# A change to a kernel

A Trainium2 kernel in raw Bass. Each change is traced through the code before it is run; then its result is given, and at the end why.

## The inputs

From the reference program:

~~~python
D_MODEL = 1024
BATCH = 1
SEQ = 512
DEPTH = 2
CTX_LEN = 256
GRID_W = 64
HEAD_DIM = 64
N_MIXERS = 4
GROUP_WIDTH = D_MODEL // N_MIXERS
GROUP_HEADS = GROUP_WIDTH // HEAD_DIM
Q_BLOCK = 128
MLA_NOPE = HEAD_DIM
MLA_ROPE = HEAD_DIM // 2
MLA_V = HEAD_DIM
MLA_KV_RANK = D_MODEL // 8
SWA_KV_HEADS = GROUP_HEADS // 2
SWA_WINDOW = 128
SWA_BLOCK = 128
NA_KH = 8
NA_KW = 16
NA_QB_W = 16
NA_KB_W = NA_QB_W + NA_KW
RET_CHUNK = 128
PEER_HEADS = 8
PEER_NKEYS = 128
PEER_EXPERTS = PEER_NKEYS * PEER_NKEYS
PEER_TOPK = 16
PEER_DKEY = 256
PEER_TOKEN_BLOCK = 128
ADA_CHUNKS = 6
ROPE_BASE = 10000.0
EPS = 1e-6
NEG_INF = -1e30
IN_SPLITS = (
    GROUP_HEADS * (MLA_NOPE + MLA_ROPE),
    MLA_KV_RANK,
    MLA_ROPE,
    GROUP_HEADS * HEAD_DIM,
    SWA_KV_HEADS * HEAD_DIM,
    SWA_KV_HEADS * HEAD_DIM,
    GROUP_WIDTH,
    GROUP_WIDTH,
    GROUP_WIDTH,
    GROUP_WIDTH,
    GROUP_WIDTH,
    GROUP_WIDTH,
    GROUP_WIDTH,
    GROUP_WIDTH,
)
def setup_inputs(seed: int = 0) -> dict:
    key = jax.random.key(seed)
    ks = jax.random.split(key, 26)
    f32 = jnp.float32
    L, D, H = DEPTH, D_MODEL, GROUP_HEADS
    nrm = lambda k, shape, s: jax.random.normal(k, shape, f32) * s
    gain = lambda k, shape: 1.0 + 0.02 * jax.random.normal(k, shape, f32)
    decay0 = jnp.asarray(np.log(2.0 ** (5 + np.arange(H)) - 1.0), f32)
    return {
        "x": nrm(ks[0], (BATCH, SEQ, D), 1.0),
        "c": nrm(ks[1], (BATCH, D), 1.0),
        "ctx": nrm(ks[2], (BATCH, CTX_LEN, D), 1.0),
        "c_ctx": nrm(ks[3], (D,), 1.0),
        "ada_w": nrm(ks[4], (L, D, ADA_CHUNKS * D), 0.5 * D ** -0.5),
        "ada_b": nrm(ks[5], (L, ADA_CHUNKS * D), 0.01),
        "norm_mix_g": gain(ks[6], (L, D)),
        "w_in": nrm(ks[7], (L, D, IN_WIDTH), D ** -0.5),
        "mla_kv_norm_g": gain(ks[8], (L, MLA_KV_RANK)),
        "mla_w_ukv": nrm(ks[9], (L, MLA_KV_RANK, H * (MLA_NOPE + MLA_V)), MLA_KV_RANK ** -0.5),
        "swa_sink": nrm(ks[10], (L, H), 0.5),
        "na_rpb": nrm(ks[11], (L, H, 2 * NA_KH - 1, 2 * NA_KW - 1), 0.1),
        "ret_decay_f": decay0 + nrm(ks[12], (L, H), 0.1),
        "ret_decay_b": decay0 + nrm(ks[13], (L, H), 0.1),
        "ret_gn_f": gain(ks[14], (L, GROUP_WIDTH)),
        "ret_gn_b": gain(ks[15], (L, GROUP_WIDTH)),
        "mix_beta": gain(ks[16], (L, D)),
        "w_out": nrm(ks[17], (L, D, D), D ** -0.5),
        "norm_ffn_g": gain(ks[18], (L, D)),
        "peer_wq": nrm(ks[19], (L, D, PEER_HEADS * PEER_DKEY), D ** -0.5),
        "peer_k1": nrm(ks[20], (L, PEER_NKEYS, PEER_DKEY // 2), (PEER_DKEY // 2) ** -0.5),
        "peer_k2": nrm(ks[21], (L, PEER_NKEYS, PEER_DKEY // 2), (PEER_DKEY // 2) ** -0.5),
        "peer_u": nrm(ks[22], (L, PEER_EXPERTS, D), D ** -0.5),
        "peer_v": nrm(ks[23], (L, PEER_EXPERTS, D), 0.5),
        "final_norm_g": gain(ks[24], (D,)),
    }
def setup_inputs(seed=0):
    import zlib
    import numpy as np
    out = dict(_drawn_inputs(seed))
    spreads = {}
    factors = {'ada_b': 2.798,
     'norm_mix_g': 4.054,
     'mla_kv_norm_g': 8.0,
     'swa_sink': 8.0,
     'na_rpb': 8.0,
     'ret_gn_f': 7.492,
     'ret_gn_b': 7.307,
     'mix_beta': 5.813,
     'norm_ffn_g': 24.704,
     'final_norm_g': 8.216}
    for name, (base, spread) in spreads.items():
        noise = np.random.default_rng([zlib.crc32(name.encode()), seed]).standard_normal(out[name].shape)
        drawn = base * np.exp(spread * noise) if base else spread * noise
        out[name] = jnp.asarray(drawn.astype(out[name].dtype))
    for name, factor in factors.items():
        out[name] = (out[name] * factor).astype(out[name].dtype)
    return out
~~~

## The kernel

This version passes the check below. Parts that the changes do not touch are left out, as marked.

~~~python
from contextlib import ExitStack
import numpy as np
import concourse.bass as bass
from concourse import mybir
F32 = mybir.dt.float32
U32 = mybir.dt.uint32
ALU = mybir.AluOpType
ACT = mybir.ActivationFunctionType
AX = mybir.AxisListType.X
P = 128
D = 1024
KD = D // P
LAYERS = 2
NCTX, NLAT = 256, 512
TILES = (NCTX + NLAT) // P
CT = NCTX // P
TOK = NCTX + NLAT
HEADS, HD = 4, 64
GW = HEADS * HD
MLA_QK = 96
GRID = 64
ROWS = NLAT // GRID
# ... lines 23 to 26 left out
CH = 512
GROUP_K = 4
WRING = 3
ADA_CHUNKS = 6 * D // CH
# ... lines 31 to 33 left out
MOD_BETWEEN = ((4, 5, 6), (7,), (8,), (9,), (10,), (11,))
PH, NKEYS, TOPK = 8, 128, 16
SLOTS = PH * TOPK
EXPERTS = NKEYS * NKEYS
EPS = 1e-6
NEG = -1e30
MLA_SCALE = float(MLA_QK) ** -0.5
CHOOSE_FROM = 6
CHOOSE_EVERY = 2
CHOOSE_STEPS = 23
GATES_AT = 54
# ... lines 45 to 51 stand in the diff
    first = np.clip(np.arange(4) * 16 - 8, 0, GRID - 16)
    return [int(v) for v in np.minimum(first, GRID - 32)]
def na_mask():
    out = np.zeros((4, P, ROWS, 32), np.float32)
    p = np.arange(P)
    for j, cb in enumerate(col_starts()):
        q = 16 * j + 8 * (p // HD) + p % 8
        cs = np.clip(q - 8, 0, GRID - 16)[:, None]
        k = cb + np.arange(32)[None, :]
        ok = (k >= cs) & (k < cs + 16)
        out[j] = np.where(ok, 0.0, NEG)[:, None, :]
    return out.reshape(4, P, ROWS, 4, 8).transpose(0, 1, 3, 2, 4).reshape(4, P, 256)
def constants():
# ... lines 65 to 67 left out
    pos = np.zeros((P, 2, P), np.float32)
    pos[:, 0], pos[:, 1] = i + 1, P - i
# ... lines 70 to 72 left out
    tok = np.arange(NLAT)
    grid = np.stack([tok // GRID, tok % GRID], -1).astype(np.float32)
    def rope(dim):
# ... lines 76 to 79 left out
        return both.reshape(NLAT // P, P, 4 * quarter).transpose(1, 0, 2)
    return {
        "c_ident": np.eye(P, dtype=np.float32),
        "c_ret": ret.reshape(P, 4 * P),
        "c_pos": np.concatenate([pos.reshape(P, 2 * P), kpos], 1),
# ... lines 85 to 100 left out
def attention_items(kind, layer):
    items = []
    for t in range(CT if layer == LAYERS - 1 else 0, TILES):
        for h in range(HEADS):
            if t < CT:
                spans = [(0, NCTX)]
            elif kind == "mla":
                spans = [(0, TOK)]
            elif kind == "swa":
                lo, hi = max(t - 1, CT), min(t + 2, TILES)
                spans = [(0, NCTX), (lo * P, (hi - lo) * P)]
            else:
                spans = [(0, NCTX), (NCTX + ROWS * col_starts()[t - CT], 256)]
            items.append((t, h, spans))
    return items
def first_layer_counts():
    c = {}
    for value, names in (
        (TILES, "c0 c0r c1 c1r c4 c4e c5 c5d c5e ckn ckr cks kd qe qt rke rkt sqe sqt u vme vmm "
                "ge gx gr gv oc inner osq pfb rg rm ro ry rye ryt stg xa xf"),
        (PH * TILES, "istg"),
        (2 * TILES, "op og xo"),
        (4, "c2 c2e c3 c3e"),
        (HEADS, "kn kne qd qdt"),
        (1, "cd cke ckq ckt dabs dex dln kr krc kre krr krt krz kte lg kd8 st"),
        (2 * HEADS, "dt dtm"),
        (4 * PH, "fq fqe fs fse"),
        (ADA_CHUNKS, "mpp mpc mps mrow"),
        (4 * HEADS, "nb"),
        (16 * 2, "nt rtab gt gt2"),
        (16 * 8, "small"),
        (TILES - CT, "rope rop2"),
# ... lines 133 to 142 stand in the diff
    for r in range(UVRING):
        c[f"uv{r}"] = 16 * TILES * slot_uses(r)
    return c
def slot_uses(r):
    return (SLOTS - 1 - r) // UVRING + 1
def groups(layer):
    tiles = list(range((0, CT)[layer], TILES))
    return tiles[:FIRST_GROUP[layer]], tiles[FIRST_GROUP[layer]:]
def query_done(j):
    return next(q for q in range(REST_PAIRS) if KD * 2 * PH * (q + 1) // REST_PAIRS >= KD * (j + 1))
def keys_at(j):
# ... lines 154 to 163 left out
def build(nc, a, out):
    ctx = ExitStack()
    with ctx:
# ... lines 167 to 169 left out
        def S(name):
            if name not in sems:
                sems[name] = ctx.enter_context(nc.semaphore(name))
            return sems[name]
        xs = sb("xs", [P, TILES, D])
        hT = sb("hT", [P, KD, TOK])
        yT = sb("yT", [P, KD, TOK])
        wring = sb("wring", [P, WRING, GROUP_K, CH])
# ... lines 178 to 195 left out
        ps = ctx.enter_context(nc.psum_tensor("ps", [P, 8, 512], F32))
        def view(at, shape, dt=None):
            n = int(np.prod(shape))
            assert at + n <= X_WORDS, (at, shape)
            v = X[:, at:at + n]
            if dt is not None:
                v = v.bitcast(dt)
            if len(shape) == 2:
                v = v.rearrange("p (a b) -> p a b", b=shape[1])
            elif len(shape) == 3:
                v = v.rearrange("p (a b c) -> p a b c", b=shape[1], c=shape[2])
            elif len(shape) == 4:
                v = v.rearrange("p (a b c d) -> p a b c d", b=shape[1], c=shape[2], d=shape[3])
            return v
        K = 256
        cX = view(100 * K, [KD, 2])
        cE = view(100 * K + 32, [KD, 2])
        pick = ones[:, 2:4]
        qm = view(0, [HEADS, TOK]); km = view(12 * K, [HEADS, TOK]); vm = view(24 * K, [TILES, GW])
        sq = view(30 * K, [2, TOK]); sk = view(36 * K, [1, TOK]); vs = view(39 * K, [TILES, P])
        nq = view(42 * K, [2, TOK]); nk = view(48 * K, [2, TOK]); vn = view(54 * K, [9, GW])
        nbias = view(63 * K, [2, 256]); rpbt = view(65 * K, [HEADS, ROWS, NA_PITCH]); nmask = view(71 * K, [4, 256])
        pr = view(75 * K, [2, TOK]); pT = view(81 * K, [2, TOK])
        prow = view(87 * K, [3, CH]); yr = view(93 * K, [2, GW])
        ckvT = view(63 * K, [TOK]); ckv = view(66 * K, [TILES, P])
        rq = view(0, [2, TOK]); rk = view(6 * K, [2, TOK]); rkr = view(12 * K, [TILES, GW])
        rv = view(18 * K, [TILES, GW]); gate = view(24 * K, [TILES, 2 * GW])
        qd = view(42 * K, [2, 2, TOK]); dt_ = view(54 * K, [2, HEADS, P]); rtab = view(58 * K, [4, P])
        st = view(60 * K, [TILES, 4, P]); qdt = view(72 * K, [2, 2, P])
        kd = view(75 * K, [TILES, 2, GW]); pfb = view(75 * K, [2, 2, HEADS * P])
        on = view(87 * K, [3, 2 * GW]); osq = view(93 * K, [2 * GW]); gn = view(40 * K, [2 * GW])
        gates = view(42 * K, [2, D]); hrow = view(62 * K, [2, D]); junk = view(70 * K, [D])
        mrow = view(87 * K, [2, CH]); adab = view(91 * K, [2, CH])
# ... lines 229 to 250 stand in the diff
        adot = small[:, 0:SLOTS]; agel = small[:, SLOTS:2 * SLOTS]
        gstage = small[:, 2 * SLOTS:3 * SLOTS]; istage = small[:, 3 * SLOTS:4 * SLOTS].bitcast(U32)
        top = small[:, 4 * SLOTS:5 * SLOTS].rearrange("p (h k) -> p h k", k=TOPK)
        gx = small[:, 5 * SLOTS:7 * SLOTS].rearrange("p (a b) -> p a b", b=SLOTS)
        istage_2 = small[:, 7 * SLOTS:8 * SLOTS].bitcast(U32)
        istages = (istage, istage_2)
        def by_columns(g):
            return wring[:, g % WRING, :, :].rearrange("p a b -> p (a b)").rearrange("p (k n) -> p k n", n=CH // 2)
        counts = first_layer_counts()
        def B(name, layer):
            return counts[name] if layer else 0
        scores_d = nc.dram_tensor("scores", (TILES, P, 2 * PH, NKEYS), F32, kind="Internal").ap()
        mods = nc.dram_tensor("mods", (LAYERS, 2, 6 * D), F32, kind="Internal").ap()
        block = ctx.enter_context(nc.Block())
        LAST = LAYERS - 1
        first_out = [0, CT]
        @block.sync
        def _(sp):
            sp.dma_start(cE, a["c"]).then_inc(S("c_in"), 16)
            done, halves = [], [0]
            def send(L, w, col, name, count, split):
                for half in range(2):
                    g = len(done)
                    if g >= WRING:
                        sp.wait_ge(S(done[g - WRING][0]), done[g - WRING][1])
                    w3 = w.rearrange("(k p) n -> p k n", p=P)
                    if split:
                        sp.dma_start(wring[:, g % WRING, :, :], w3[:, half * GROUP_K:(half + 1) * GROUP_K, col:col + CH]).then_inc(S(f"w{g % WRING}"), 16)
                    else:
                        c0 = col + half * CH // 2
                        sp.dma_start(by_columns(g), w3[:, :, c0:c0 + CH // 2]).then_inc(S(f"w{g % WRING}"), 16)
# ... lines 282 to 289 left out
            sp.dma_start(ident[:, :], a["c_ident"]).then_inc(S("id_in"), 16)
            sp.dma_start(xs[:, 0:CT, :], a["ctx"].rearrange("(t p) d -> p t d", p=P)).then_inc(S("in"), 16)
            sp.dma_start(xs[:, CT:TILES, :], a["x"].rearrange("(t p) d -> p t d", p=P)).then_inc(S("in"), 16)
            sp.dma_start(swam[:, :, :], a["c_swa"].rearrange("p (a b) -> p a b", b=P)).then_inc(S("in"), 16)
            sp.dma_start(ptab[:, :], a["c_pos"]).then_inc(S("in"), 16)
            sp.dma_start(rope16[:, :, :, :, :].rearrange("p a b c d -> p (a b c d)"), a["c_rope16"]).then_inc(S("in"), 16)
            sp.dma_start(rope32[:, :, :, :, :].rearrange("p a b c d -> p (a b c d)"), a["c_rope32"]).then_inc(S("in"), 16)
            sp.dma_start(iota[:, :], a["c_iota"]).then_inc(S("in"), 16)
            for c in range(1, ADA_CHUNKS):
                send(0, a["ada_w"][0], c * CH, "mpp", c + 1, True)
            for L in range(LAYERS):
                made = TILES - first_out[L]
                stream = [(a["w_in"][L], col, name, count, split) for col, name, count, split in (
                    (C_QCKV, "c0", TILES, True), (C_SWA, "c1", TILES, True), (C_NAQK, "c2", 4, False),
                    (C_NAV_RQ, "c3", 4, False), (C_RKV, "c4", TILES, True), (C_GATE, "c5", made, True))]
                after = {}
                if L < LAST:
                    mod = [(L + 1, a["ada_w"][L + 1], c * CH, "mpp", c + 1, True) for c in range(ADA_CHUNKS)]
                    after = {len(stream) - 1: mod[:MOD_EARLY[1]], len(stream): mod[MOD_EARLY[1]:MOD_EARLY[2]], len(stream) + 1: mod[MOD_EARLY[2]:]}
                stream += [(a["w_out"][L], c * CH, "op", (c + 1) * made, True) for c in range(2)]
                stream += [(a["peer_wq"][L], c * CH, "fq", 4 * (c + 1), False) for c in range(4)]
                for i, chunk in enumerate(stream):
                    send(L, *chunk)
                    for m in after.get(i, ()):
# ... lines 314 to 324 stand in the diff
                    send(L, a["peer_wq"][L], c * CH, "fq", 2 * PH + 4 * (c + 1), False)
                load_scores(rest, 2 if len(first) > 1 else 1)
            for t in range(TILES - CT):
                sp.wait_ge(S("fin"), t + 1)
                sp.dma_start(out[t * P:(t + 1) * P, :], xs[:, CT + t, :]).then_inc(S("out"), 16)
            sp.wait_ge(S("out"), 16 * (TILES - CT))
        @block.tensor
        def _(pe):
            wg = [0]
            def take(n=2):
# ... lines 335 to 341 left out
            def rows_chunk(L, tiles, ready, between=None, ctx_from=0, free=None):
                for half in range(2):
                    g = take(1)
                    for kk in range(GROUP_K):
                        k = half * GROUP_K + kk
                        for i, t in enumerate(tiles):
                            if k == 0 and free:
                                pe.wait_ge(free[0], free[1] + i + 1)
                            c0 = ctx_from if L == LAST and t < CT else 0
                            m = pe.matmul(ps[:, t, c0:CH], hT_or_y[0][:, k, t * P:(t + 1) * P],
                                          wring[:, g % WRING, kk, c0:CH], start=(k == 0), stop=(k == KD - 1))
# ... lines 353 to 360 left out
            for L in range(LAYERS):
# ... lines 362 to 404 left out
                pe.wait_ge(S("mrow"), B("mrow", L) + ADA_CHUNKS)
                pe.wait_ge(S("n_hT"), nb_(0, L) + TILES)
                pe.wait_ge(S("small"), B("small", L) + 16 * 8)
# ... lines 408 to 563 left out
                for v in range(9):
                    if v >= 2:
                        pe.wait_ge(S("vne"), B("vne", L) + v - 1)
                    first = v * P if v < CT else NCTX + HD * (v - CT)
# ... lines 568 to 642 left out
                if L < LAST:
# ... lines 644 to 647 left out
                norm_transposes(1, tiles, lambda i, t: h2[:, t, :],
                                None if L == LAST else lambda i: modulation(L + 1, MOD_BEFORE_FFN[i]))
                pe.wait_ge(S("n_hT"), nb_(1, L) + len(tiles))
                first, rest = groups(L)
                wq = [None]
                def query(group, n_, j, k):
                    c0, N = group[0] * P, len(group) * P
                    if k == 0:
                        if j % 2 == 0:
                            wq[0] = take(1)
                        if n_ or j >= 2:
                            pe.wait_ge(S("fqe"), B("fqe", L) + 2 * PH * n_ + j - 1)
# ... lines 660 to 663 left out
                def key_scores(group, n_, j):
                    pe.wait_ge(S("fqe"), B("fqe", L) + 2 * PH * n_ + j + 1)
                    if n_ or j >= 2:
                        pe.wait_ge(S("fse"), B("fse", L) + 2 * PH * n_ + j - 1)
                    for i in range(len(group)):
                        m = pe.matmul(ps[:, 6 + j % 2, i * P:(i + 1) * P], qTb[:, j % 2, i * P:(i + 1) * P], keysT[:, j % 2, :],
                                      start=True, stop=True)
                    m.then_inc(S("fs"), 1)
                for j in range(2 * PH):
                    for k in range(KD):
                        query(first, 0, j, k)
                    if j:
# ... lines 676 to 682 stand in the diff
                        for h in range(2):
                            v0 = uvr[:, s % UVRING, D + 512 * h:D + 512 * h + 512]
                            v1 = uvr[:, (s + 1) % UVRING, D + 512 * h:D + 512 * h + 512]
                            ends = dict(start=(s == 0), stop=(s == SLOTS - 2))
                            pe.matmul(ps[0:HD, h, :], dg(slice(0, HD), s), v0[0:HD], **ends)
                            pe.matmul(ps[HD:P, 2 + h, :], dg(slice(HD, P), s), v0[HD:P], **ends)
                            pe.matmul(ps[HD:P, h, :], dg(slice(0, HD), s + 1), v1[0:HD], **ends)
                            m = pe.matmul(ps[0:HD, 2 + h, :], dg(slice(HD, P), s + 1), v1[HD:P], **ends)
                        m.then_inc(S("em"), 1)
                        if i == len(first) - 1:
                            for j in range(2 * PH):
                                if keys_at(j) == q:
                                    key_scores(rest, 1, j)
                            blocks = KD * 2 * PH
# ... lines 697 to 699 left out
        def _(act):
# ... lines 701 to 703 left out
            def last_squares(t):
                i = t - CT
                act.wait_ge(S("xf"), B("xf", LAST) + (i + 1 if t == TILES - 1 else TILES - 1 - CT))
                nc.scalar.activation(gjunk, xs[:, t, :], ACT.Square, accum_out=stat[:, 0, t:t + 1]).then_inc(S("fsq"), 1)
                act.wait_ge(S("fsq"), i + 1)
                nc.scalar.activation(stat[:, 1, t:t + 1], stat[:, 0, t:t + 1], ACT.Sqrt, scale=1.0 / D, bias=eps[:, 0:1]).then_inc(S("frt"), 1)
            for L in range(LAYERS):
# ... lines 711 to 715 left out
                def load_bias(M, c):
                    act.dma_start(mod_place(M, c)[1][0:1, :], a["ada_b"][M:M + 1, c * CH:(c + 1) * CH]).then_inc(S(f"ab{c % 2}"), 16)
                def modulation(M, chunks, end):
                    def row_out(c):
# ... lines 720 to 724 left out
                        act.dma_start(mods[M, :, c * CH:(c + 1) * CH], mod_place(M, c)[0][0:2, :]).then_inc(S(f"ms{c % 2}"), 16)
# ... lines 726 to 735 left out
                def squares(tag, tiles):
                    act.wait_ge(S("eps"), 1)
                    for i, t in enumerate(tiles):
                        if tag:
                            act.wait_ge(S("xo"), B("xo", L) + len(tiles) + i + 1)
                        nc.scalar.activation(junk, xs[:, t, :], ACT.Square, accum_out=stat[:, 0, t:t + 1]).then_inc(S("n_sq"), 1)
                        act.wait_ge(S("n_sq"), nb_(tag, L) + i + 1)
                        nc.scalar.activation(stat[:, 1, t:t + 1], stat[:, 0, t:t + 1], ACT.Sqrt, scale=1.0 / D, bias=eps[:, 0:1]).then_inc(S("n_rt"), 1)
                def load_tables(M, tag, chunks):
                    for q in range(2):
                        act.wait_ge(S(f"ms{q}"), B(f"ms{q}", M) + 16 * (chunks // 2))
                    tabs, gain = norm_tables[tag]
                    for s in range(2):
                        for w, c in ((0, 3 * tag + 1), (1, 3 * tag)):
                            act.dma_start(tabs[:, 2 * s + w, :], mods[M, s:s + 1, c * D:(c + 1) * D].partition_broadcast(P).rearrange("a b c -> a (b c)")).then_inc(S("n_tab"), 16)
                    g = a["norm_ffn_g"] if tag else a["norm_mix_g"]
                    act.dma_start(gain, g[M:M + 1, :].partition_broadcast(P).rearrange("a b c -> a (b c)")).then_inc(S("n_tab"), 16)
# ... lines 753 to 773 left out
                for q in range(2):
                    act.wait_ge(S(f"ms{q}"), B(f"ms{q}", L) + 16 * (ADA_CHUNKS // 2))
# ... lines 776 to 864 left out
                for b in range(4):
                    act.wait_ge(S("c3"), B("c3", L) + b + 1)
                    if b < 2:
                        nc.scalar.activation(by_strip(pr[:, b, NCTX:TOK]), ps[:, b, :].rearrange("p (r s c) -> p r s c", r=ROWS, c=8), ACT.Copy)
                        nc.scalar.activation(pr[:, b, 0:NCTX], ps[:, 4 + b, 0:NCTX], ACT.Copy).then_inc(S("c3e"), 1)
# ... lines 870 to 925 left out
                for s in range(2):
                    act.dma_start(gates[:, s, :], mods[L, s:s + 1, 2 * D:3 * D].partition_broadcast(P).rearrange("a b c -> a (b c)")).then_inc(S("gt"), 16)
                load_tables(L, 1, ADA_CHUNKS)
                if L < LAST:
                    modulation(L + 1, range(MOD_EARLY[1], MOD_EARLY[2]), ADA_CHUNKS)
                squares(1, tiles)
                norm(1, tiles, None if L == LAST else lambda i: modulation(L + 1, MOD_BEFORE_FFN[i], ADA_CHUNKS))
                first, rest = groups(L)
                def query_out(group, n_, j):
                    N = len(group) * P
                    act.wait_ge(S("fq"), B("fq", L) + 2 * PH * n_ + j + 1)
                    if n_ or j >= 2:
                        act.wait_ge(S("fs"), B("fs", L) + 2 * PH * n_ + j - 1)
                    nc.scalar.activation(qTb[:, j % 2, 0:N], ps[:, 4 + j % 2, 0:N], ACT.Copy).then_inc(S("fqe"), 1)
                def store_scores(group, n_, j):
                    act.wait_ge(S("fse"), B("fse", L) + 2 * PH * n_ + j + 1)
                    if len(group) > 1:
                        act.dma_start(scores_d[group[1]:group[-1] + 1, :, j, :].rearrange("t p n -> p t n"),
                                      stage[:, j % 2, P:len(group) * P].rearrange("p (t n) -> p t n", n=NKEYS)).then_inc(S(f"sd{j % 2}"), 16)
                for j in range(2 * PH):
                    if j >= 2:
                        store_scores(first, 0, j - 2)
                    query_out(first, 0, j)
                store_scores(first, 0, 2 * PH - 2)
                store_scores(first, 0, 2 * PH - 1)
                if L < LAST:
                    for q in range(2):
                        act.wait_ge(S(f"ms{q}"), B(f"ms{q}", L + 1) + 16 * (ADA_CHUNKS // 2))
                for s in range(2):
                    row = a["final_norm_g"] if L == LAST and s == 0 else mods[L, s:s + 1, 5 * D:6 * D]
                    act.dma_start(gtabs[s], row.partition_broadcast(P).rearrange("a b (c d) -> a (b c) d", d=NCTX)).then_inc(S("gt2"), 16)
                act.wait_ge(S("gx"), B("gx", L) + 1)
                nc.scalar.activation(gx[:, 1, :], gx[:, 0, :], ACT.Exp).then_inc(S("ge"), 1)
# ... lines 959 to 966 stand in the diff
                            if scores_at(j) + 1 == q:
                                store_scores(rest, 1, j)
# ... lines 969 to 987 stand in the diff
            link = Chain(v, S("dve"))
            link.own = S("max_steps")
            v.memset(ones[:, 0:2], 1.0)
            v.memset(cT[:, :, :], 0.0)
            v.memset(eps, EPS).then_inc(S("eps"), 1)
            v.wait_ge(S("ce"), 1)
            link(v.tensor_scalar(cX, cX, 1.0, None, ALU.add))
            link(v.reciprocal(cX, cX))
            v.tensor_tensor(cT[:, :, 0:2], cE, cX, ALU.mult).then_inc(S("silu"), 1)
            v.wait_ge(S("id_in"), 16)
            v.reduce_sum(pick, ident[:, :].rearrange("p (j q) -> p q j", j=GROUP_K)[:, 0:2, :], AX).then_inc(S("picked"), 1)
            def last_norm(t):
                v.wait_ge(S("frt"), t - CT + 1)
                link(v.reciprocal(stat[:, 2, t:t + 1], stat[:, 1, t:t + 1]))
                x4 = xs[:, t, :].rearrange("p (a b) -> p a b", b=NCTX)
                v.scalar_tensor_tensor(x4, x4, stat[:, 2, t:t + 1], gtabs[0], ALU.mult, ALU.mult).then_inc(S("fin"), 1)
            for L in range(LAYERS):
# ... lines 1005 to 1007 left out
                def scale_tables(M, tag):
                    v.wait_ge(S("n_tab"), 16 * 5 * (2 * M + tag + 1))
                    tabs, gain = norm_tables[tag]
                    for s in range(2):
                        m = v.scalar_tensor_tensor(tabs[:, 2 * s, :], tabs[:, 2 * s, :], 1.0, gain, ALU.add, ALU.mult)
                    m.then_inc(S("n_scale"), 1)
                def norm(tag, tiles, rows, free):
                    v.wait_ge(S("n_scale"), 2 * L + tag + 1)
                    tabs, gain = norm_tables[tag]
                    for i, t in enumerate(tiles):
# ... lines 1018 to 1023 left out
                        link(v.scalar_tensor_tensor(r, xs[:, t, :], stat[:, 2, t:t + 1], tabs[:, 2 * s, :], ALU.mult, ALU.mult))
                        v.tensor_tensor(r, r, tabs[:, 2 * s + 1, :], ALU.add).then_inc(S("n_h"), 1)
# ... lines 1026 to 1043 left out
                for t in range(TILES):
                    v.wait_ge(S("ckr"), B("ckr", L) + t + 1)
                    v.tensor_tensor_reduce(pT[:, 0, 0:P], ckv[:, t, :], ckv[:, t, :], 1.0, 0.0, ALU.mult, ALU.add, stat[:, 0, t:t + 1]).then_inc(S("cks"), 1)
# ... lines 1047 to 1055 left out
                v.wait_ge(S("small"), B("small", L) + 16 * 8)
                link(v.reciprocal(stat[:, 2, 0:TILES], stat[:, 1, 0:TILES]))
                for t in range(TILES):
                    v.scalar_tensor_tensor(ckv[:, t, :], ckv[:, t, :], stat[:, 2, t:t + 1], gkv[:, :], ALU.mult, ALU.mult).then_inc(S("ckn"), 1)
# ... lines 1060 to 1069 left out
                def attention(kind):
# ... lines 1071 to 1073 left out
                    for i in range(N + 2):
                        if i < N:
# ... lines 1076 to 1090 left out
                            if kind == "swa":
                                v.tensor_scalar(att[:, 1, c:c + 1], att[:, 0, c:c + 1], smallw[:, h:h + 1], -1.0, ALU.max, ALU.mult).then_inc(S("a_nm"), 1)
                            else:
                                v.tensor_scalar(att[:, 1, c:c + 1], att[:, 0, c:c + 1], -MLA_SCALE if kind == "mla" else -1.0, None, ALU.mult).then_inc(S("a_nm"), 1)
# ... lines 1095 to 1101 left out
                        if i >= 2:
# ... lines 1103 to 1114 left out
                            v.tensor_scalar(yr[:, g % 2, h * HD:(h + 1) * HD], ps[:, 6 + j % 2, 0:HD],
                                            att[:, 5, c:c + 1], None, ALU.mult).then_inc(S("a_y"), 1)
# ... lines 1117 to 1124 left out
                v.tensor_tensor(rsm[:, 48:56], rsm[:, 36:44], ptab[:, 2 * P:2 * P + 8], ALU.mult).then_inc(S("lg"), 1)
                for i in range(8):
                    d, h = i // 4, i % 4
                    v.wait_ge(S("dt"), B("dt", L) + i + 1)
                    v.tensor_tensor(dt_[:, d, h, :], dt_[:, d, h, :], rtab[:, 2 + d, :], ALU.mult).then_inc(S("dtm"), 1)
                for i in range(4):
                    b, d = i // 2, i % 2
                    v.wait_ge(S("qdt"), B("qdt", L) + i + 1)
                    v.tensor_tensor(qd[:, b, d, lo * P:TOK].rearrange("p (t q) -> p t q", q=P), rq[:, b, lo * P:TOK].rearrange("p (t q) -> p t q", q=P),
                                    qdt[:, b, d, :].unsqueeze(1).to_broadcast([P, TILES - lo, P]), ALU.mult).then_inc(S("qd"), 1)
# ... lines 1135 to 1156 left out
                for j in range(n + 3):
# ... lines 1158 to 1178 left out
                    if j >= 3:
# ... lines 1180 to 1185 left out
                        v.tensor_tensor(o, o, rsm[:, 28:36].unsqueeze(2).to_broadcast([P, 8, HD]), ALU.mult).then_inc(S("rm"), 1)
# ... lines 1187 to 1192 left out
                for c in range(2):
                    for i, t in enumerate(tiles):
# ... lines 1195 to 1197 left out
                        v.tensor_tensor(hrow[:, q % 2, 0:CH], ps[:, t, :], gates[:, s, c * CH:(c + 1) * CH], ALU.mult).then_inc(S("og"), 1)
                        v.wait_ge(S("og"), B("og", L) + q + 1)
                        v.tensor_tensor(xs[:, t, c * CH:(c + 1) * CH], xs[:, t, c * CH:(c + 1) * CH], hrow[:, q % 2, 0:CH], ALU.add).then_inc(S("xo"), 1)
                v.wait_ge(S("xo"), B("xo", L) + 2 * len(tiles))
                norm(1, tiles, lambda i, t: h2[:, t, :], False)
                def choose_keys(scores, halves):
                    for w in halves:
                        m = v.max(v12[:, w, 0:8], scores(w))
                    link.then_max(m)
                    for w in halves:
                        v.max_index(i12[:, w, 0:8], v12[:, w, 0:8], scores(w))
                        m = v.match_replace(tk[:, w, :], v12[:, w, 0:8], scores(w), -3e38)
                    link.then_max(m)
                    for w in halves:
                        m = v.max(v12[:, w, 8:16], tk[:, w, :])
                    link.then_max(m)
                    for w in halves:
                        m = v.max_index(i12[:, w, 8:16], v12[:, w, 8:16], tk[:, w, :])
                    link.then_max(m)
                def choose_pairs(top, out, h):
# ... lines 1218 to 1229 left out
                    for w in range(2):
                        link(v.tensor_tensor(oh, pabf[:, w, :].unsqueeze(2).to_broadcast([P, TOPK, TOPK]),
                                             iota[:, :].unsqueeze(1).to_broadcast([P, TOPK, TOPK]), ALU.is_equal))
                        link(v.tensor_tensor(oh, oh, i12f[:, w, :].unsqueeze(1).to_broadcast([P, TOPK, TOPK]), ALU.mult))
                        link(v.reduce_sum(sel[:, w, :], oh, AX))
                    link(v.tensor_scalar(sel[:, 0, :], sel[:, 0, :], float(NKEYS), float(L * EXPERTS), ALU.mult, ALU.add))
                    return v.tensor_tensor(out, sel[:, 0, :], sel[:, 1, :], ALU.add)
                def gates_ahead(n_):
                    v.tensor_tensor(gx[:, 0, :].rearrange("p (h k) -> p h k", k=TOPK), top, top[:, :, 0:1].to_broadcast([P, PH, TOPK]), ALU.subtract).then_inc(S("gx"), 1)
                    v.wait_ge(S("ge"), B("ge", L) + n_ + 1)
                    g3 = gx[:, 1, :].rearrange("p (h k) -> p h k", k=TOPK)
                    link(v.reduce_sum(gs[:, 0, :], g3, AX))
                    link(v.reciprocal(gs[:, 1, :], gs[:, 0, :]))
                    link(v.tensor_tensor(gx[:, 0, :].rearrange("p (h k) -> p h k", k=TOPK), g3, gs[:, 1, :].unsqueeze(2).to_broadcast([P, PH, TOPK]), ALU.mult))
                first, rest = groups(L)
                def indices(i, h):
                    last = choose_pairs(top, istages[i % 2][:, h * TOPK:(h + 1) * TOPK], h)
                    last.then_inc(S("istg"), 1)
                    v.wait_ge(S("istg"), B("istg", L) + PH * i + h + 1)
                def scores_in(group, n_, j):
                    N = len(group) * P
                    v.wait_ge(S("fs"), B("fs", L) + 2 * PH * n_ + j + 1)
                    if len(group) > 1 and (j >= 2 or n_ and len(first) > 1):
                        stored = n_ if len(first) > 1 else 0
                        v.wait_ge(S(f"sd{j % 2}"), B(f"sd{j % 2}", L) + 16 * (PH * stored + j // 2))
                    v.tensor_copy(stage[:, j % 2, 0:N], ps[:, 6 + j % 2, 0:N]).then_inc(S("fse"), 1)
                def staged(w):
                    return stage[:, w, 0:P]
                if L < LAST:
                    for q in range(2):
                        v.wait_ge(S(f"ms{q}"), B(f"ms{q}", L + 1) + 16 * (ADA_CHUNKS // 2))
                v.wait_ge(S("kn"), B("kn", L) + HEADS)
                link(v.tensor_tensor(ident2, ident[:, 0:HD], ident[:, HD:P], ALU.add))
                for j in range(2 * PH):
                    scores_in(first, 0, j)
                    if j % 2:
                        v.wait_ge(S("fse"), B("fse", L) + j + 1)
                        choose_keys(staged, (0, 1))
# ... lines 1268 to 1300 stand in the diff
                            if scores_at(j) == q:
                                scores_in(rest, 1, j)
                                v.wait_ge(S("fse"), B("fse", L) + 2 * PH + j + 1)
                            if scores_at(j) + j % 2 == q:
                                choose_keys(staged, (j % 2,))
                            if j % 2 and scores_at(j) + 2 == q:
                                indices(i + 1, j // 2)
                        if last_one and L < LAST and q == NQ // 2:
                            scale_tables(L + 1, 0)
                        if last_one and L == LAST and q == NQ // 2:
                            v.wait_ge(S("gt2"), B("gt2", L) + 32)
                            for t_ in range(CT, TILES - 1):
# ... lines 1313 to 1334 stand in the diff
        def _(g):
            for L in range(LAYERS):
                n = f"_{L}"
                lo = first_out[L]
                if L:
                    g.wait_ge(S("layer"), L)
                sm = S("small")
                def bc(src, k=P):
                    return src.partition_broadcast(k).rearrange("a b c -> a (b c)")
                g.dma_start(wkr[:, :, :], a["w_in"][L].rearrange("(k p) n -> p k n", p=P)[:, :, C_KR:C_KR + 32]).then_inc(sm, 16)
                g.dma_start(wukv[:, :], a["mla_w_ukv"][L]).then_inc(sm, 16)
# ... lines 1346 to 1361 left out
                for j in range(4 * HEADS):
# ... lines 1363 to 1366 left out
                    g.tensor_tensor(nbias[:, j % 2, :].rearrange("p (s r c) -> p s r c", r=ROWS, c=8),
                                    rpbt[:, h, :, off:off + 32].rearrange("p r (s c) -> p s r c", c=8),
                                    nmask[:, t, :].rearrange("p (s r c) -> p s r c", r=ROWS, c=8), ALU.add).then_inc(S("nb"), 1)
# ... lines 1370 to 1373 left out
                for i in range(TILES - lo):
                    g.wait_ge(S("c5e"), B("c5e", L) + i + 1)
                    g.tensor_tensor(gate[:, i + lo, :], gate[:, i + lo, :], gn, ALU.mult).then_inc(S("c5d"), 1)
                g.wait_ge(S("c5d"), B("c5d", L) + TILES - lo)
                for i in range(TILES - lo):
                    o = on[:, i % 3, :]
                    g.wait_ge(S("rm"), B("rm", L) + i + 1)
                    g.tensor_tensor(o, o, gate[:, i + lo, :], ALU.mult).then_inc(S("rg"), 1)
                    g.wait_ge(S("rg"), B("rg", L) + i + 1)
                    g.tensor_tensor(o[:, 0:GW], o[:, 0:GW], o[:, GW:2 * GW], ALU.add).then_inc(S("ry"), 1)
                def gathers(i):
                    for s in range(SLOTS):
                        if s % TOPK == 0:
                            g.wait_ge(S("istg"), B("istg", L) + PH * i + s // TOPK + 1)
                            g.sem_inc(S("asked"), 1)
                        if s >= UVRING or i:
                            used = s - UVRING if s >= UVRING else s + UVRING * (slot_uses(s) - 1) - SLOTS
                            g.wait_ge(S("em"), B("em", L) + SLOTS // BATCH * i + (used + SLOTS) // BATCH - SLOTS // BATCH + 1)
                            g.sem_inc(S("asked"), 1)
                        g.indirect_dma_start(uvr[:, s % UVRING, :], None, a["uv"],
                                             bass.IndirectOffsetOnAxis(ap=istages[i % 2][:, s:s + 1], axis=0)).then_inc(S(f"uv{s % UVRING}"), 16)
# ... lines 1395 to 1399 left out
    L = LAYERS
# ... lines 1401 to 1433 left out
~~~

## The check

Each version is built for the chip and then run in the instruction-level simulator with its race detector on. The run must end, and the outputs must be finite and agree with the reference within bounds. A version can fail by a data race, a semaphore race, a deadlock, NaN or inf, wrong values, a read of memory that it has not written, or a refusal by the build. The simulator fills memory that was never written with NaN and refuses most reads of bytes that still belong to an earlier tile. The race detector takes semaphore waits and drains, with what follows from them, as order. Queue order serves between TensorE's matmuls and transposes, except in the row-tile case below; on another engine it does not order a compute instruction's write after an earlier compute instruction's read, whatever the distance. It also counts as data races, when nothing orders them, two engines on one PSUM bank and 32-partition quadrant, reads included; two matmuls from different row tiles of one tiling mode into one bank and quadrant; and two Pool instructions in which different Q7 cores both read or both write the same 16 partitions, the cores being counted from each operand's start partition. A wait on an engine's compute instruction covers its earlier compute instructions. Most reads of SBUF or PSUM bytes last written under another tensor's name are refused, padding included.

## Change 1, to the kernel above

~~~diff
--- before.py
+++ after.py
@@ -45,7 +45,8 @@
 FIRST_GROUP = (CT, 1)
 REST_PAIRS = 52
 REST_GATES_AT = 59
-UVRING = 8
+LAST_TABLES_AT = 8
+UVRING = 9
 DGRING = 16
 BATCH = 2
 def col_starts():
@@ -133,10 +134,10 @@
         (CT + 7, "vne vnt"),
         (16 * ADA_CHUNKS // 2, "ms0 ms1 ab0 ab1"),
         (2 * 16 * PH, "sd0 sd1"),
-        (16 * (TILES - 2), "sl"),
-        (TILES * SLOTS, "dg"),
-        (TILES * SLOTS // BATCH, "dot gel em"),
-        (TILES, "fold"),
+        (16 * PH // 2 * (TILES - 2), "sl0 sl1"),
+        (TILES * SLOTS, "dg dot gel"),
+        (TILES * SLOTS // BATCH, "em"),
+        (TILES, "fold evac"),
     ):
         for name in names.split():
             c[name] = value
@@ -229,22 +230,22 @@
         ptab = sb("ptab", [P, 2 * P + 8])
         krrow = view(69 * K, [TILES, MLA_QK])
         rsm = sb("rsm", [P, 64])
-        qTb = view(64 * K, [2, NLAT]); stage = view(68 * K, [2, NLAT])
         uvr = view(0, [UVRING, 2 * D])
-        scn = view(72 * K, [2 * PH, NKEYS])
-        tk = view(80 * K, [2, NKEYS]); cand = view(81 * K, [TOPK, TOPK]); cand2 = view(82 * K, [TOPK * TOPK])
-        oh = view(83 * K, [TOPK, TOPK]); v12 = view(84 * K, [2, TOPK]); i12 = view(84 * K + 32, [2, TOPK], U32)
-        i12f = view(84 * K + 64, [2, TOPK]); pos = view(84 * K + 96, [TOPK], U32); pab = view(84 * K + 112, [2, TOPK], U32)
-        pabf = view(84 * K + 144, [2, TOPK]); sel = view(84 * K + 176, [2, TOPK]); gs = view(84 * K + 208, [2, PH])
+        qTb = view(72 * K, [2, NLAT]); stage = view(76 * K, [2, NLAT])
+        scn = view(80 * K, [2, 2, NKEYS])
+        tk = view(82 * K, [2, NKEYS]); cand = view(83 * K, [TOPK, TOPK]); cand2 = view(84 * K, [TOPK * TOPK])
+        oh = view(85 * K, [TOPK, TOPK]); v12 = view(86 * K, [2, TOPK]); i12 = view(86 * K + 32, [2, TOPK], U32)
+        i12f = view(86 * K + 64, [2, TOPK]); pos = view(86 * K + 96, [TOPK], U32); pab = view(86 * K + 112, [2, TOPK], U32)
+        pabf = view(86 * K + 144, [2, TOPK]); sel = view(86 * K + 176, [2, TOPK]); gs = view(86 * K + 208, [2, PH])
         mod_early = (view(36 * K, [2, CH]), view(96 * K, [2, CH]))
         def mod_place(M, c):
             rows, bias = (mrow, adab) if M == 0 else mod_early
             return rows[:, c % 2, :], bias[:, c % 2, :]
         h2 = yT[:, :, :].rearrange("p a b -> p (a b)").rearrange("p (t d) -> p t d", d=D)
         norm_tables = ((h2[:, 0:4, :], h2[:, 4, :]), (view(0, [4, D]), view(16 * K, [D])))
-        small = view(85 * K, [D]); xt = view(89 * K, [D]); gjunk = view(93 * K, [D])
+        small = view(87 * K, [D]); gjunk = view(91 * K, [D])
         ident2 = wukv[:, 0:HD]; by4 = hT[:, 0:4, 0:NCTX]; dg4 = hT[:, 4:8, 0:NCTX]
-        gtabs = (by4, view(97 * K, [4, NCTX]))
+        gtabs = (by4, view(95 * K, [4, NCTX]))
         def dg(rows, s):
             c = s % DGRING
             return dg4[rows, c // 4, c % 4 * HD:(c % 4 + 1) * HD]
@@ -314,11 +315,12 @@
                         send(*m)
                 lo = first_out[L]
                 def load_scores(group, stored):
+                    for q in range(2 if len(group) > 1 else 0):
+                        sp.wait_ge(S(f"sd{q}"), B(f"sd{q}", L) + 16 * PH * stored)
                     for t in group[1:]:
-                        for q in range(2):
-                            sp.wait_ge(S(f"sd{q}"), B(f"sd{q}", L) + 16 * PH * stored)
-                        sp.wait_ge(S("istg"), B("istg", L) + PH * (t - lo))
-                        sp.dma_start(scn, scores_d[t]).then_inc(S("sl"), 16)
+                        for h in range(PH):
+                            sp.wait_ge(S("istg"), B("istg", L) + PH * (t - lo) + max(h - 1, 0))
+                            sp.dma_start(scn[:, h % 2, :, :], scores_d[t, :, 2 * h:2 * h + 2, :]).then_inc(S(f"sl{h % 2}"), 16)
                 first, rest = groups(L)
                 load_scores(first, 1)
                 for c in range(4):
@@ -676,7 +678,9 @@
                         key_scores(first, 0, j - 1)
                 key_scores(first, 0, 2 * PH - 1)
                 for i in range(len(tiles)):
-                    pe.wait_ge(S("stg"), B("stg", L) + i + 1)
+                    if i:
+                        pe.wait_ge(S("fold"), B("fold", L) + i)
+                        pe.wait_ge(S("evac"), B("evac", L) + i)
                     for q in range(SLOTS // BATCH):
                         s = q * BATCH
                         pe.wait_ge(S("dg"), B("dg", L) + SLOTS * i + s + 2)
@@ -959,8 +963,9 @@
                 def expert_gelus(i, ahead):
                     with_rest = i == len(first) - 1
                     for q in range(SLOTS // BATCH):
-                        act.wait_ge(S("dot"), B("dot", L) + (SLOTS // BATCH) * i + q + 1)
-                        nc.scalar.activation(agel[:, q * BATCH:(q + 1) * BATCH], adot[:, q * BATCH:(q + 1) * BATCH], ACT.Gelu).then_inc(S("gel"), 1)
+                        for s in range(q * BATCH, (q + 1) * BATCH):
+                            act.wait_ge(S("dot"), B("dot", L) + SLOTS * i + s + 1)
+                            nc.scalar.activation(agel[:, s:s + 1], adot[:, s:s + 1], ACT.Gelu).then_inc(S("gel"), 1)
                         for j in range(2 * PH if with_rest else 0):
                             if keys_at(j) == q:
                                 query_out(rest, 1, j)
@@ -969,19 +974,19 @@
                         if ahead and q == (REST_GATES_AT if with_rest else GATES_AT):
                             act.wait_ge(S("gx"), B("gx", L) + i + 2)
                             nc.scalar.activation(gx[:, 1, :], gx[:, 0, :], ACT.Exp).then_inc(S("ge"), 1)
+                        if not ahead and q == LAST_TABLES_AT:
+                            act.wait_ge(S("xf"), B("xf", L) + i)
+                            if L < LAST:
+                                load_tables(L + 1, 0, ADA_CHUNKS)
+                            else:
+                                for t in range(CT, TILES - 1):
+                                    last_squares(t)
                     act.wait_ge(S("em"), B("em", L) + (SLOTS // BATCH) * (i + 1))
-                    x2 = xt.rearrange("p (a b) -> p a b", b=CH)
+                    x2 = h2[:, i + lo, :].rearrange("p (a b) -> p a b", b=CH)
                     nc.scalar.activation(x2[0:HD], ps[HD:P, 0:2, :], ACT.Copy)
                     nc.scalar.activation(x2[HD:P], ps[0:HD, 2:4, :], ACT.Copy).then_inc(S("fold"), 1)
-                for i in range(len(tiles) - 1):
-                    expert_gelus(i, True)
-                if L < LAST:
-                    act.wait_ge(S("stg"), B("stg", L) + len(tiles))
-                    load_tables(L + 1, 0, ADA_CHUNKS)
-                if L == LAST:
-                    for t in range(CT, TILES - 1):
-                        last_squares(t)
-                expert_gelus(len(tiles) - 1, False)
+                for i in range(len(tiles)):
+                    expert_gelus(i, i < len(tiles) - 1)
             last_squares(TILES - 1)
         @block.vector
         def _(v):
@@ -1268,33 +1273,50 @@
                         indices(0, j // 2)
                 gates_ahead(0)
                 NQ = SLOTS // BATCH
+                def evacuate(i):
+                    v.wait_ge(S("em"), B("em", L) + NQ * (i + 1))
+                    gj = gjunk.rearrange("p (a b) -> p a b", b=CH)
+                    v.tensor_copy(gj[0:HD], ps[0:HD, 0:2, :])
+                    v.tensor_copy(gj[HD:P], ps[HD:P, 2:4, :]).then_inc(S("evac"), 1)
+                def accumulate(i):
+                    t = i + lo
+                    v.wait_ge(S("evac"), B("evac", L) + i + 1)
+                    v.wait_ge(S("fold"), B("fold", L) + i + 1)
+                    v.wait_ge(S("gt2"), B("gt2", L) + 32)
+                    link(v.tensor_tensor(gjunk, gjunk, h2[:, t, :], ALU.add))
+                    g4 = gjunk.rearrange("p (a b) -> p a b", b=NCTX)
+                    v.tensor_tensor(g4, g4, gtabs[0 if t < CT else 1], ALU.mult).then_inc(S("xa"), 1)
+                    v.wait_ge(S("xa"), B("xa", L) + i + 1)
+                    v.tensor_tensor(xs[:, t, :], xs[:, t, :], gjunk, ALU.add).then_inc(S("xf"), 1)
+                    v.wait_ge(S("xf"), B("xf", L) + i + 1)
                 def tile_body(i, s, ahead, last_one=False):
                     t = i + lo
-                    v.tensor_copy(gstage[:, :], gx[:, 0, :])
-                    v.tensor_copy(xt, h2[:, t, :]).then_inc(S("stg"), 1)
+                    v.tensor_copy(gstage[:, :], gx[:, 0, :]).then_inc(S("stg"), 1)
                     v.wait_ge(S("stg"), B("stg", L) + i + 1)
-                    def diagonals(q):
-                        v.wait_ge(S("gel"), B("gel", L) + NQ * i + q + 1)
+                    with_rest = i == len(first) - 1
+                    for q in range(NQ):
                         for s_ in range(q * BATCH, (q + 1) * BATCH):
+                            uses = slot_uses(s_ % UVRING)
+                            v.wait_ge(S(f"uv{s_ % UVRING}"), B(f"uv{s_ % UVRING}", L) + 16 * uses * i + 16 * (s_ // UVRING + 1))
+                            v.tensor_tensor_reduce(uvr[:, s_ % UVRING, 0:D], h2[:, t, :], uvr[:, s_ % UVRING, 0:D], 1.0, 0.0, ALU.mult, ALU.add,
+                                                   adot[:, s_:s_ + 1]).then_inc(S("dot"), 1)
+                        if i and q == 0:
+                            evacuate(i - 1)
+                        for s_ in range(q * BATCH, (q + 1) * BATCH):
+                            v.wait_ge(S("gel"), B("gel", L) + SLOTS * i + s_ + 1)
                             if s_ >= DGRING:
                                 v.wait_ge(S("em"), B("em", L) + NQ * i + (s_ - DGRING) // 2 + 1)
                             v.tensor_scalar(dg(slice(0, P), s_), ident2, agel[:, s_:s_ + 1], gstage[:, s_:s_ + 1], ALU.mult, ALU.mult).then_inc(S("dg"), 1)
-                    with_rest = i == len(first) - 1
-                    for q in range(NQ):
-                        if ahead and q == CHOOSE_FROM and not with_rest:
-                            v.wait_ge(S("sl"), B("sl", L) + 16 * (i + 1 if i < len(first) else i))
-                        for s_ in range(q * BATCH, (q + 1) * BATCH):
-                            uses = slot_uses(s_ % UVRING)
-                            v.wait_ge(S(f"uv{s_ % UVRING}"), B(f"uv{s_ % UVRING}", L) + 16 * uses * i + 16 * (s_ // UVRING + 1))
-                            m = v.tensor_tensor_reduce(uvr[:, s_ % UVRING, 0:D], xt, uvr[:, s_ % UVRING, 0:D], 1.0, 0.0, ALU.mult, ALU.add, adot[:, s_:s_ + 1])
-                        m.then_inc(S("dot"), 1)
-                        if q:
-                            diagonals(q - 1)
+                        if i and q == 1:
+                            accumulate(i - 1)
                         step = (q - CHOOSE_FROM) // CHOOSE_EVERY
                         h, part = step // 3, step % 3
                         if ahead and not with_rest and (q - CHOOSE_FROM) % CHOOSE_EVERY == 0 and 0 <= h < PH:
                             if part < 2:
-                                choose_keys(lambda w: scn[:, 2 * h + w, :], (part,))
+                                if part == 0:
+                                    loaded = i if i < len(first) else i - 1
+                                    v.wait_ge(S(f"sl{h % 2}"), B(f"sl{h % 2}", L) + 16 * (PH // 2 * loaded + h // 2 + 1))
+                                choose_keys(lambda w: scn[:, h % 2, w, :], (part,))
                             else:
                                 indices(i + 1, h)
                         for j in range(2 * PH if with_rest else 0):
@@ -1313,22 +1335,11 @@
                                 last_norm(t_)
                         if ahead and q == (REST_GATES_AT if with_rest else GATES_AT) + 1:
                             gates_ahead(i + 1)
-                    diagonals(NQ - 1)
-                    v.wait_ge(S("fold"), B("fold", L) + i + 1)
-                    v.wait_ge(S("gt2"), B("gt2", L) + 32)
-                    gj = gjunk.rearrange("p (a b) -> p a b", b=512)
-                    x2 = xt.rearrange("p (a b) -> p a b", b=512)
-                    v.tensor_tensor(gj[0:HD], ps[0:HD, 0:2, :], x2[0:HD], ALU.add)
-                    link(v.tensor_tensor(gj[HD:P], ps[HD:P, 2:4, :], x2[HD:P], ALU.add))
-                    g4 = gjunk.rearrange("p (a b) -> p a b", b=NCTX)
-                    v.tensor_tensor(g4, g4, gtabs[s], ALU.mult).then_inc(S("xa"), 1)
-                    v.wait_ge(S("xa"), B("xa", L) + i + 1)
-                    xrow = xs[:, t, :]
-                    v.tensor_tensor(xrow, xrow, gjunk, ALU.add).then_inc(S("xf"), 1)
-                    v.wait_ge(S("xf"), B("xf", L) + i + 1)
                 for i, t in enumerate(tiles[:-1]):
                     tile_body(i, 0 if t < CT else 1, True)
                 tile_body(len(tiles) - 1, 1, False, last_one=True)
+                evacuate(len(tiles) - 1)
+                accumulate(len(tiles) - 1)
                 v.sem_inc(S("layer"), 1)
             last_norm(TILES - 1)
         @block.gpsimd
~~~

### Trace

1. The hunks in order.
 - Constants: `LAST_TABLES_AT = 8` is new, and `UVRING` goes from 8 to 9.
 - Counts: `sl` splits into `sl0 sl1`, `dot gel` become per slot, `em` stays per batch, `evac` is new.
 - Views: `qTb` 72K, `stage` 76K, `scn` 80K as `[2, 2, NKEYS]`, chooser scratch 82K to 87K, `small` 87K, `gjunk` 91K, `gtabs[1]` 95K. `xt` goes.
 - Sync queue: scores are loaded per head into two `scn` slots.
 - TensorE: the `stg` wait becomes `fold` and `evac` waits for `i > 0`; banks 0 to 3.
 - ScalarE: one Gelu per slot, fold written into `h2`, tables loaded at q = 8 of the last tile.
 - VectorE: `evacuate` and `accumulate` are deferred into the next tile at q = 0 and q = 1; `diagonals` is no longer delayed a batch; the `xt` copy goes.

2. Layout. `uvr` is 9 * 2048 = 18432 words = 72K, ending where `qTb` begins. `qTb` ends at 76K, `stage` at 80K, `scn` (512 words) at 82K, the chooser scratch by 87K, `small` at 91K, `gjunk` at 95K, `gtabs[1]` at 99K. Nothing used at the same time overlaps. Does `gtabs[1]` meet the bias half of `mod_early` (96K to 100K)? The gate loads come after ScalarE waits for all `ms0`/`ms1` of layer L+1, so those chunks are finished. Closed.

3. Ring of 9. `slot_uses(0)` = 127 // 9 + 1 = 15, `slot_uses(1)` = 15, `slot_uses(2)` = 14.
 For s = 9, `used` is 0 and the `em` wait is 64i + 1, after slot 0's first batch. For s = 127, `used` = 118 and the wait is 64i + 60.
 For i = 1, s = 0, `used` = 0 + 126 - 128 = -2, so the wait is 64 + 63 - 64 + 1 = 64, all of tile 0. For s = 2, `used` = -9, so the wait is 64 + 59 - 64 + 1 = 60, which covers slot 119.
 VectorE's wait `16 * uses * i + 16 * (s_ // UVRING + 1)` matches. For slots reused within a tile, batch q needs at most `em` 64i + q - 3, so there the ring does not block itself.

4. Dot, Gelu, diagonals. VectorE raises `dot` per slot, and ScalarE waits for `SLOTS * i + s + 1`. `gel` is raised per slot and awaited with the same number. TensorE's `dg` wait of `SLOTS * i + s + 2` is unchanged. At s = 16 the `em` wait is 64i + 1, which frees diagonal column 0. Layer-1 bases are 768 for `dot`, `gel` and `dg`, and 384 for `em`, as the table says. Rewriting `adot[:, s]` in the next tile follows the `gel` wait, and rewriting `agel[:, s]` follows the `dot` wait. Counts agree.

5. Score loads. Layer 0 loads tiles 1, 3, 4, 5 at four increments per parity each, 16 * 4 * 4 in total. During i = 0 the wait is 16 * (h // 2 + 1); during i = 2, `loaded` = 1. In the last layer i = 1 gives `loaded` = 0.
 Reuse of `scn[:, h % 2]` waits for `istg` at PH * (t - lo) + h - 1, which says head h - 2 is finished, and that also follows VectorE's earlier `sl` wait. Closed for overwrite and for semaphore order.

6. PSUM. VectorE reads partitions 0-63 of banks 0-1 and 64-127 of banks 2-3; ScalarE reads the complement. They may share a bank but never a bank and quadrant, and the Trainium skill's PSUM page lets different quadrants of a bank be accessed together. Both wait for `em` of the whole tile. TensorE's next `start=True` waits for `fold` and `evac` at i. For i = 0 the `dg` wait stands after VectorE's earlier work. Each PSUM copy has one PSUM input, so it is legal.

7. The fold now overwrites `h2[:, i + lo, :]`. Could a dot still be reading it? ScalarE has waited for every `dot` of the tile, so no. `accumulate` waits for `fold` before reading it.
 Table loads into `h2[:, 0:5]` in layer 0 wait for `xf` = 5, after `accumulate(4)`, and tile 5 uses `h2[:, 5, :]`.
 In the last layer, `last_squares` writes `gjunk` after `xf` = 3. The later `evacuate(3)` follows Gelu waits that cover those squares.

8. Wait cycle? At tile 1, q = 0, VectorE does two dots and then waits for `em` 64. All of tile 0's diagonals were issued in tile 0, so TensorE gets there. ScalarE folds without needing tile 1. No cycle.

9. The removed tail of `tile_body` also carried waits. Before, `diagonals(NQ - 1)` was followed by `v.wait_ge(S("fold"), ...)`. `fold` follows ScalarE's wait for the tile's last `em`, and `em` follows TensorE's wait for `dg`. Every diagonal instruction was therefore complete before the next tile began.
 What still stands between the last diagonal and the next tile's first instruction?

10. Tile 0 of layer 0, q = 63. VectorE runs the dots for slots 126 and 127, waits for `gel` 127, waits for `em` (126 - 16) // 2 + 1 = 56, and issues the diagonal reading `gstage[:, 126:127]`. It then waits for `gel` 128 and `em` 56 again and issues the one reading `gstage[:, 127:128]`.
 After that, `(63 - 6) % 2` is 1, so no choosing step runs. `with_rest` is false for i = 0. `gates_ahead` ran at q = 55. No wait is left in the tile.

11. Tile 1 opens with `v.tensor_copy(gstage[:, :], gx[:, 0, :]).then_inc(S("stg"), 1)`, which writes all 128 columns. Has any wait covered the reads of columns 112 to 127? `em` = 56 means 56 batches, slots 0 to 111. The `gel` 128 wait reaches back to dot 127, which precedes both diagonals of the batch; through VectorE's earlier instructions it covers diagonals only up to slot 125. So columns 126 and 127 remain.

12. Could the copy's own order serve? It is a VectorE write after a VectorE read of the same bytes, and the check says queue order does not order that off TensorE, whatever the distance. The `stg` wait comes after the write. `evacuate(0)`, whose `em` wait would cover the diagonals, comes later still, at q = 0 after the dots. The copy is not put through `link`, and no drain is shown. The suspicion is not closed: the read of `gstage[:, 126:128]` by the last two diagonals and the write by the next tile's copy have no order.

13. Other deferred buffers. `gjunk` is rewritten by `evacuate` only after the `xf` wait of the previous `accumulate`. Its first sum waits for `evac` and `fold`, and the multiply follows a `link`. `gx[:, 0, :]` is rewritten after the `stg` wait. These close.

14. Ranking. The only fault found is the write of `gstage` at the start of tile 1 in layer 0, against the reads by slots 126 and 127 of tile 0. It does not depend on the schedule, as no semaphore path joins the pair, and it repeats at later tiles. No deadlock or bad count comes before it. On an in-order pipeline the values may well be right, but the detector is forecast to report a data race.

Verdict before the run: it fails with a data race (chance of passing: 7 in 100).

### Result

The version deadlocked.

~~~text
DeadlockException: Deadlock detected!
simulate(): machine quiescent with 52 timeline(s) still parked — deadlock:
  core 0 I-12205: parked on SemWait { wait: SyncWait { sync_type: semaphore, id: 219, ant_name: Some("gx"), wait_mode: sem_ge_imm, wait_value: Some(2), wait_reg: None }, receive_overhead_ns: 8 }
  core 0 I-18302: parked on SemWait { wait: SyncWait { sync_type: semaphore, id: 222, ant_name: Some("gel"), wait_mode: sem_ge_imm, wait_value: Some(111), wait_reg: None }, receive_overhead_ns: 11 }
  core 0 I-227: parked on SemWait { wait: SyncWait { sync_type: semaphore, id: 115, ant_name: Some("fq"), wait_mode: sem_ge_imm, wait_value: Some(18), wait_reg: None }, receive_overhead_ns: 0 }
[cut]
~~~

## Trying a fix

ScalarE is parked on `gx` 2 and VectorE on `gel` 111; the remaining entries are cut, apart from an `fq` 18 wait. In tile 0, `gx` 2 is awaited at the end of ScalarE's q = 54, after `gel` 110. `gates_ahead(1)` raises it at the end of VectorE's q = 55. The change ended the one-batch delay of `diagonals`, so q = 55 now first awaits `gel` 111, a Gelu that ScalarE issues only after its `gx` wait. That is a cycle, and 59 against 60 repeats it with the rest group. ScalarE must do the Exp one batch later; moving `gates_ahead` earlier could precede indices whose times rest on left-out lines. The separate `gstage` race of steps 10 to 12 also stands; a `dg` wait before the copy supplies its order.

~~~diff
--- before.py
+++ after.py
@@ -972,5 +972,5 @@
                             if scores_at(j) + 1 == q:
                                 store_scores(rest, 1, j)
-                        if ahead and q == (REST_GATES_AT if with_rest else GATES_AT):
+                        if ahead and q == (REST_GATES_AT if with_rest else GATES_AT) + 1:
                             act.wait_ge(S("gx"), B("gx", L) + i + 2)
                             nc.scalar.activation(gx[:, 1, :], gx[:, 0, :], ACT.Exp).then_inc(S("ge"), 1)
@@ -1292,4 +1292,5 @@
                 def tile_body(i, s, ahead, last_one=False):
                     t = i + lo
+                    v.wait_ge(S("dg"), B("dg", L) + SLOTS * i)
                     v.tensor_copy(gstage[:, :], gx[:, 0, :]).then_inc(S("stg"), 1)
                     v.wait_ge(S("stg"), B("stg", L) + i + 1)
~~~

ScalarE now gives `gel` 112 before it awaits `gx` 2, so VectorE finishes its q = 55 diagonals and raises `gx`; q = 60 works alike, and both stay below 64. The counts of `gx` and `ge` do not change. The `dg` wait of `SLOTS * i` counts diagonals already issued, so it cannot block, and it covers the reads of columns 126 and 127. The risk left is a race in the moved views or in left-out lines, hidden until now by the deadlock. Chance of passing: 77 in 100.

The patched version passed the check.

The run confirms that the deadlock is gone; the patched version was not run on a chip. The later Exp cures the cycle. It gives up nothing of the change, except that the Exp and the `gx` wait stand one ScalarE batch later. The `dg` hunk was not run alone, so its need is not proven; at i = 0 it adds nothing. Dropping the `+ 1` of VectorE's `gates_ahead` line is another place to mend, so the try's "ScalarE must do the Exp one batch later" is too strict. For `GATES_AT` the printed lines allow it, since the last chooser step is at q = 52. For `REST_GATES_AT` the try's doubt rests on left-out lines.

## Why change 1 failed

The rule comes from the code and the message: two in-order queues each wait for the other's later instruction. The kernel before had the same q = 55 call, but `diagonals(q - 1)` protected it: there VectorE needed only batch 54's Gelus, which ScalarE issues before its `gx` wait. The same waits would hang a chip (not run).

The trace in hindsight. Step 10 went wrong: it says "`gates_ahead` ran at q = 55". That call was assumed reached, and the ScalarE line it answers was never set beside it. Step 8 looked for a cycle only at tile 1, q = 0. Step 4 matched the `gel` numbers but not the order of the waits, although step 1 had recorded that `diagonals` lost its one-batch delay. Writing both queues out for q = 54 and 55 would have shown the cycle.

Step 14's "No deadlock or bad count comes before it" is therefore false, and so is the verdict's kind of failure: the run deadlocked and reported no data race. The `gstage` race of steps 11 and 12 stands at tile 1, which the failing run never reached. By the stated check it is likely real in the failing version, but no run showed it. The patched version closes it with `v.wait_ge(S("dg"), B("dg", L) + SLOTS * i)` before the copy.

To carry over. When a change removes a delay or moves a wait between two engines, write both queues out at each pass where they also exchange another semaphore, here `gx` against `gel`, and check that the two waits do not both stand before the instruction the other needs.
